# A change to a kernel

A Trainium2 kernel in Tile. Each change is traced through the code before it is run; then its result is given, and at the end why.

## The inputs

From the reference program:

~~~python
D_MODEL = 1024
BATCH = 1
SEQ = 512
DEPTH = 2
GRID_W = 64
N_MIXERS = 4
GROUP_WIDTH = D_MODEL // N_MIXERS
HEAD_DIM = 64
Q_BLOCK = 128
EPS = 1e-6
NA_HEADS = GROUP_WIDTH // HEAD_DIM
NA_WIN_ROWS = 8
NA_WIN_COLS = 16
DIFF_HEADS = GROUP_WIDTH // HEAD_DIM
DIFF_QK_DIM = HEAD_DIM // 2
DIFF_V_DIM = HEAD_DIM
GQA_HEADS = GROUP_WIDTH // HEAD_DIM
GQA_KV_HEADS = GQA_HEADS // 2
ROPE_THETA = 10000.0
MLA_HEADS = GROUP_WIDTH // HEAD_DIM
MLA_Q_LORA = GROUP_WIDTH
MLA_KV_LORA = GROUP_WIDTH // 2
MLA_NOPE_DIM = HEAD_DIM
MLA_ROPE_DIM = HEAD_DIM // 2
MLA_V_DIM = HEAD_DIM
D_FF = -(-8 * D_MODEL // (3 * 256)) * 256
IN_SIZES = (
    NA_HEADS * HEAD_DIM, NA_HEADS * HEAD_DIM, NA_HEADS * HEAD_DIM,
    DIFF_HEADS * 2 * DIFF_QK_DIM, DIFF_HEADS * 2 * DIFF_QK_DIM, DIFF_HEADS * DIFF_V_DIM,
    GQA_HEADS * HEAD_DIM, GQA_KV_HEADS * HEAD_DIM, GQA_KV_HEADS * HEAD_DIM,
    MLA_Q_LORA, MLA_KV_LORA, MLA_ROPE_DIM,
)
IN_WIDTH = sum(IN_SIZES)
def setup_inputs(seed: int = 0) -> dict:
    key = jax.random.key(seed)
    ks = jax.random.split(key, 21)
    def normal(k, shape, scale):
        return scale * jax.random.normal(k, shape, jnp.float32)
    def gain(k, shape):
        return 1.0 + normal(k, shape, 0.05)
    return {
        "x": normal(ks[0], (BATCH, SEQ, D_MODEL), 1.0),
        "pre_mix_norm": gain(ks[1], (DEPTH, D_MODEL)),
        "w_in": normal(ks[2], (DEPTH, D_MODEL, IN_WIDTH), D_MODEL ** -0.5),
        "na_rel_bias": normal(ks[3], (DEPTH, NA_HEADS, 2 * NA_WIN_ROWS - 1, 2 * NA_WIN_COLS - 1), 0.1),
        "diff_lambda_q1": normal(ks[4], (DEPTH, DIFF_QK_DIM), 0.1),
        "diff_lambda_k1": normal(ks[5], (DEPTH, DIFF_QK_DIM), 0.1),
        "diff_lambda_q2": normal(ks[6], (DEPTH, DIFF_QK_DIM), 0.1),
        "diff_lambda_k2": normal(ks[7], (DEPTH, DIFF_QK_DIM), 0.1),
        "diff_subln": gain(ks[8], (DEPTH, DIFF_V_DIM)),
        "gqa_q_norm": gain(ks[9], (DEPTH, HEAD_DIM)),
        "gqa_k_norm": gain(ks[10], (DEPTH, HEAD_DIM)),
        "mla_q_norm": gain(ks[11], (DEPTH, MLA_Q_LORA)),
        "mla_kv_norm": gain(ks[12], (DEPTH, MLA_KV_LORA)),
        "mla_w_uq": normal(ks[13], (DEPTH, MLA_Q_LORA, MLA_HEADS * (MLA_NOPE_DIM + MLA_ROPE_DIM)), MLA_Q_LORA ** -0.5),
        "mla_w_ukv": normal(ks[14], (DEPTH, MLA_KV_LORA, MLA_HEADS * (MLA_NOPE_DIM + MLA_V_DIM)), MLA_KV_LORA ** -0.5),
        "w_o": normal(ks[15], (DEPTH, MIX_WIDTH, D_MODEL), MIX_WIDTH ** -0.5),
        "post_mix_norm": gain(ks[16], (DEPTH, D_MODEL)),
        "pre_ffn_norm": gain(ks[17], (DEPTH, D_MODEL)),
        "ffn_w_gate_up": normal(ks[18], (DEPTH, D_MODEL, 2 * D_FF), D_MODEL ** -0.5),
        "ffn_w_down": normal(ks[19], (DEPTH, D_FF, D_MODEL), D_FF ** -0.5),
        "post_ffn_norm": gain(ks[20], (DEPTH, D_MODEL)),
    }
def setup_inputs(seed=0):
    import zlib
    import numpy as np
    out = dict(_drawn_inputs(seed))
    spreads = {}
    factors = {'na_rel_bias': 3.024,
     'diff_lambda_q2': 15.057,
     'gqa_q_norm': 8.0,
     'gqa_k_norm': 8.0,
     'mla_q_norm': 7.344,
     'mla_kv_norm': 4.343,
     'diff_lambda_q1': 2.822}
    for name, (base, spread) in spreads.items():
        noise = np.random.default_rng([zlib.crc32(name.encode()), seed]).standard_normal(out[name].shape)
        drawn = base * np.exp(spread * noise) if base else spread * noise
        out[name] = __import__('jax').numpy.asarray(drawn.astype(out[name].dtype))
    for name, factor in factors.items():
        out[name] = (out[name] * factor).astype(out[name].dtype)
    return out
~~~

## The kernel

This version passes the check below.

~~~python
import math
from contextlib import ExitStack
import concourse.bass as bass
import concourse.tile as tile
from concourse import mybir
from concourse.masks import make_identity
from concourse._compat import with_exitstack
F32 = mybir.dt.float32
F32R = mybir.dt.float32r
AF = mybir.ActivationFunctionType
ALU = mybir.AluOpType
AX = mybir.AxisListType
P = 128
S = 512
D = 1024
DEPTH = 2
EPS = 1e-6
NT = S // P
ND = D // P
NF = 2816 // P
CH = 1024
ATTN_SCALE = 64 ** -0.5
DIFF_SCALE = 32 ** -0.5
MLA_SCALE = 96 ** -0.5
@with_exitstack
def encoder_kernel(
    ctx: ExitStack,
    tc: tile.TileContext,
    x, win_f, win_v, win_g, win_m, wuq, wukv, wo, wgu, wdn, nrm, natab, alibi,
    gqw, mlw, subw, lamv, cosg, sing, cosk, sink, cosq, sinq, out,
):
    nc = tc.nc
    V, A, G, PE, SP = nc.vector, nc.scalar, nc.gpsimd, nc.tensor, nc.sync
    const = ctx.enter_context(tc.tile_pool(name="const", bufs=1))
    wp = ctx.enter_context(tc.tile_pool(name="wp", bufs=1))
    gp = ctx.enter_context(tc.tile_pool(name="gp", bufs=1))
    sm = ctx.enter_context(tc.tile_pool(name="sm", bufs=1))
    ps = ctx.enter_context(tc.tile_pool(name="ps", bufs=1, space=bass.MemoryType.PSUM))
    PSB = {"mm": 2, "sc": 3, "tp": 2, "av": 1}
    def bank(tag):
        return ps.tile([P, 512], F32, name=f"ps_{tag}", tag=tag, bufs=PSB[tag])
    def small(n, tag, bufs=8):
        return sm.tile([P, n], F32, name=tag, tag=tag, bufs=bufs)
    ident = const.tile([P, P], F32, name="ident")
    make_identity(nc, ident)
    mhalf = const.tile([P, 8], F32, name="mhalf")
    V.memset(mhalf, -0.5)
    bones = const.tile([P, 2], F32, name="bones")
    V.memset(bones, 0.0)
    V.memset(bones[0:64, 0:1], 1.0)
    V.memset(bones[64:128, 1:2], 1.0)
    cosg_t = const.tile([P, NT, 64], F32, name="cosg_t")
    sing_t = const.tile([P, NT, 64], F32, name="sing_t")
    cosk_t = const.tile([P, NT, 32], F32, name="cosk_t")
    sink_t = const.tile([P, NT, 32], F32, name="sink_t")
    xs = gp.tile([P, NT, D], F32, name="xs")
    for t in range(NT):
        SP.dma_start(xs[:, t, :], x[:, t, :])
    def load_norm(l, j):
        w = gp.tile([P, D], F32, name="nw", tag="nw", bufs=1)
        SP.dma_start(w, nrm[l, j])
        return w
    wcnt = [0]
    def load_w(src, n, lo_eng="v"):
        raw = wp.tile([P, CH], F32, name="raw", tag="raw", bufs=3)
        hi = wp.tile([P, CH], F32R, name="whi", tag="whi", bufs=4)
        lo = wp.tile([P, CH], F32R, name="wlo", tag="wlo", bufs=4)
        SP.dma_start(raw[:, :n], src)
        A.activation(hi[:, :n], raw[:, :n], AF.Copy)
        e = G if lo_eng == "g" else V
        e.tensor_tensor(lo[:, :n], raw[:, :n], hi[:, :n].bitcast(F32), ALU.subtract)
        return hi, lo
    def rstd_from(ss, n, inv):
        r = small(n, "rs")
        V.tensor_scalar(r, ss, inv, EPS, ALU.mult, ALU.add)
        o = small(n, "rstd")
        G.tensor_tensor(o, r, mhalf[:, :n], ALU.pow)
        return o
    def split(dst_hi, dst_lo, src, scale=None):
        if scale is None:
            A.activation(dst_hi, src, AF.Copy)
            V.tensor_tensor(dst_lo, src, dst_hi.bitcast(F32), ALU.subtract)
        else:
            A.activation(dst_hi, src, AF.Copy if isinstance(scale, float) else AF.Identity, scale=scale)
            V.scalar_tensor_tensor(dst_lo, src, scale, dst_hi.bitcast(F32), ALU.mult, ALU.subtract)
    def mm3(o, lh, ll, rh, rl, start, stop):
        PE.matmul(o, lh, rh, start=start, stop=False)
        PE.matmul(o, ll, rh, start=False, stop=False)
        PE.matmul(o, lh, rl, start=False, stop=stop)
    def prenorm_tile(t, w, hT_h, hT_l, wk):
        ss = small(1, "ss")
        junk = wk.tile([P, D], F32, name="junk", tag="junk", bufs=1)
        A.activation(junk, xs[:, t, :], AF.Square, accum_out=ss)
        r = rstd_from(ss, 1, 1.0 / D)
        xn = wk.tile([P, D], F32, name="xn", tag="xn", bufs=1)
        V.scalar_tensor_tensor(xn, xs[:, t, :], r, w, ALU.mult, ALU.mult)
        for g in range(2):
            tp = bank("tp")
            for j in range(4):
                d = 4 * g + j
                PE.transpose(tp[:, j * P:(j + 1) * P], xn[:, d * P:(d + 1) * P], ident)
            tv = tp.rearrange("p (j q) -> p j q", j=4)
            split(hT_h[:, 4 * g:4 * g + 4, t * P:(t + 1) * P],
                  hT_l[:, 4 * g:4 * g + 4, t * P:(t + 1) * P], tv)
    def postnorm_tile(t, halves, w, tmp):
        ss = small(2, "ss2")
        for h in range(2):
            junk = tmp()
            A.activation(junk, halves[h], AF.Square, accum_out=ss[:, h:h + 1])
        st = small(1, "sst")
        V.tensor_tensor(st, ss[:, 0:1], ss[:, 1:2], ALU.add)
        r = rstd_from(st, 1, 1.0 / D)
        for h in range(2):
            sl = slice(h * 512, (h + 1) * 512)
            u = tmp()
            V.scalar_tensor_tensor(u, halves[h], r, w[:, sl], ALU.mult, ALU.mult)
            V.tensor_tensor(xs[:, t, sl], xs[:, t, sl], u, ALU.add)
    def new_hT():
        h = gp.tile([P, ND, S], F32R, name="hT_h", tag="hT_h")
        lo = gp.tile([P, ND, S], F32R, name="hT_l", tag="hT_l")
        return h, lo
    SP.dma_start(cosg_t, cosg)
    SP.dma_start(sing_t, sing)
    SP.dma_start(cosk_t, cosk)
    SP.dma_start(sink_t, sink)
    def mixers(l, hT_h, hT_l, ap):
        done = set()
        def stk():
            return ap.tile([P, S], F32R, name="stk", tag="stk", bufs=14)
        def tmp():
            return ap.tile([P, S], F32, name="tmp", tag="tmp", bufs=2)
        def new_mix():
            return ap.tile([P, S], F32, name="mix", tag="mix", bufs=ND)
        def new_p():
            return ap.tile([P, S], F32, name="p", tag="p", bufs=8)
        def new_v():
            return ap.tile([P, NT, P], F32R, name="v", tag="v", bufs=8)
        def new_tab():
            return ap.tile([P, CH], F32, name="tab", tag="tab", bufs=2)
        def proj_feat(src):
            hi, lo = load_w(src, 1024, "g")
            o = bank("mm")
            for d in range(ND):
                sl = slice(d * P, (d + 1) * P)
                mm3(o, hi[:, sl], lo[:, sl], hT_h[:, d, :], hT_l[:, d, :], d == 0, d == ND - 1)
                if d % 2 == 1:
                    yield 1.3
            return o
        def load_tok(src, n):
            return [load_w(src[c], 2 * n, "g") for c in range(4)]
        def proj_tok(ws, n, t):
            o = bank("mm")
            for d in range(ND):
                hi, lo = ws[d // 2]
                sl = slice((d % 2) * n, (d % 2) * n + n)
                tt = slice(t * P, (t + 1) * P)
                mm3(o[:, :n], hT_h[:, d, tt], hT_l[:, d, tt], hi[:, sl], lo[:, sl], d == 0, d == ND - 1)
                if d % 2 == 1:
                    yield 1.3
            return o
        def hl(src, scale=None):
            h, lo = stk(), stk()
            split(h, lo, src, scale)
            return h, lo
        def cp(dst, src):
            SP.dma_start(dst.bitcast(F32), src.bitcast(F32))
        def put_v(tiles, t, src):
            for j, vt in enumerate(tiles):
                s_ = src[:, j * 64:(j + 1) * 64]
                A.activation(vt[:, t, 0:64], s_, AF.Copy)
                V.tensor_tensor(vt[:, t, 64:128], s_, vt[:, t, 0:64].bitcast(F32), ALU.subtract)
        def pair_q(o, scale):
            h, lo = hl(o, scale)
            qa, qb = stk(), stk()
            cp(qa[0:64, :], h[0:64, :])
            cp(qa[64:128, :], lo[0:64, :])
            cp(qb[0:64, :], h[64:128, :])
            cp(qb[64:128, :], lo[64:128, :])
            return qa, qb
        def pair_k(o):
            h, lo = hl(o)
            res = []
            for b in range(2):
                kh, kl = stk(), stk()
                for c in range(2):
                    cp(kh[c * 64:c * 64 + 64, :], h[b * 64:b * 64 + 64, :])
                    cp(kl[c * 64:c * 64 + 64, :], lo[b * 64:b * 64 + 64, :])
                res.append((kh, kl))
            return res
        lambda_init = 0.8 - 0.6 * math.exp(-0.3 * l)
        lv = tmp()
        SP.dma_start(lv[:, 0:P], lamv[l])
        lm = small(64, "lm", 1)
        V.tensor_tensor(lm[:, 0:32], lv[:, 0:32], lv[:, 32:64], ALU.mult)
        V.tensor_tensor(lm[:, 32:64], lv[:, 64:96], lv[:, 96:128], ALU.mult)
        ls = small(2, "ls", 1)
        V.tensor_reduce(ls, lm.rearrange("p (a b) -> p a b", a=2), AX.X, ALU.add)
        le = small(2, "le", 1)
        A.activation(le, ls, AF.Exp)
        nlam = small(1, "nlam", 1)
        V.tensor_tensor(nlam, le[:, 1:2], le[:, 0:1], ALU.subtract)
        V.tensor_scalar(nlam, nlam, -lambda_init, None, ALU.add)
        sw = small(1, "sw", 1)
        SP.dma_start(sw, subw[l])
        V.tensor_scalar(sw, sw, 1.0 - lambda_init, None, ALU.mult)
        gw = ap.tile([P, P], F32, name="gw", tag="gw", bufs=1)
        SP.dma_start(gw, gqw[l])
        mw = small(3, "mw", 1)
        SP.dma_start(mw, mlw[l])
        vts = [None] * ND * 2
        Q = {}
        K = {}
        def proj_stream():
            def diff_stacks(pr):
                o = yield from proj_feat(win_f[l, 2 * pr])
                h, lo = hl(o, DIFF_SCALE)
                qs = []
                for j in range(4):
                    q = stk()
                    for c, s_ in enumerate((h, h, lo, lo)):
                        cp(q[32 * c:32 * c + 32, :], s_[32 * j:32 * j + 32, :])
                    qs.append(q)
                o = yield from proj_feat(win_f[l, 2 * pr + 1])
                h, lo = hl(o)
                ks = []
                for j in range(4):
                    k = stk()
                    for c, s_ in enumerate((h, lo, h, lo)):
                        cp(k[32 * c:32 * c + 32, :], s_[32 * j:32 * j + 32, :])
                    ks.append(k)
                for hh in range(2):
                    Q["df", 2 * pr + hh] = qs[2 * hh:2 * hh + 2]
                    K["df", 2 * pr + hh] = ks[2 * hh:2 * hh + 2]
                done.add(f"df{pr}")
            yield from diff_stacks(0)
            ws = load_tok(win_v[l], 512)
            for j in range(8):
                vts[j] = new_v()
            for t in range(NT):
                o = yield from proj_tok(ws, 512, t)
                put_v(vts[0:8], t, o)
            done.add("v")
            yield from diff_stacks(1)
            for pr in range(2):
                o = yield from proj_feat(win_f[l, 4 + 2 * pr])
                qs = pair_q(o, ATTN_SCALE)
                o = yield from proj_feat(win_f[l, 5 + 2 * pr])
                ks = pair_k(o)
                for hh in range(2):
                    Q["na", 2 * pr + hh] = qs[hh]
                    K["na", 2 * pr + hh] = ks[hh]
                done.add(f"na{pr}")
            ws = load_tok(win_m[l], 416)
            kr = tmp().rearrange("p (t c) -> p t c", t=NT)
            G.memset(kr[:, :, 0:64], 0.0)
            cn = [new_mix().rearrange("p (t c) -> p t c", t=NT) for _ in range(3)]
            for t in range(NT):
                o = yield from proj_tok(ws, 416, t)
                jk = tmp()
                ss = small(2, "mss")
                A.activation(jk[:, 0:256], o[:, 0:256], AF.Square, accum_out=ss[:, 0:1])
                A.activation(jk[:, 256:384], o[:, 256:384], AF.Square, accum_out=ss[:, 1:2])
                V.tensor_scalar(ss[:, 0:1], ss[:, 0:1], 0.5, None, ALU.mult)
                r = rstd_from(ss, 2, 1.0 / 128)
                for j in range(3):
                    V.tensor_scalar(cn[j][:, t, :], o[:, j * P:(j + 1) * P], r[:, j // 2:j // 2 + 1], None, ALU.mult)
                ks_ = small(32, "kst", 2)
                V.tensor_tensor(kr[:, t, 64:96], o[:, 384:416], cosk_t[:, t, :], ALU.mult)
                V.tensor_tensor(ks_[:, 0:16], o[:, 400:416], sink_t[:, t, 0:16], ALU.mult)
                V.tensor_tensor(ks_[:, 16:32], o[:, 384:400], sink_t[:, t, 16:32], ALU.mult)
                V.tensor_tensor(kr[:, t, 64:96], kr[:, t, 64:96], ks_, ALU.add)
            cT = []
            for j in range(3):
                tp = bank("tp")
                for t in range(NT):
                    PE.transpose(tp[:, t * P:(t + 1) * P], cn[j][:, t, :], ident)
                h, lo = stk(), stk()
                split(h, lo, tp, mw[:, j:j + 1])
                cT.append((h, lo))
                yield 0.5
            tp = bank("tp")
            for t in range(NT):
                PE.transpose(tp[0:96, t * P:(t + 1) * P], kr[:, t, 0:96], ident)
            krs = stk()
            split(krs[64:96, :], krs[96:128, :], tp[64:96, :])
            uh, ul = load_w(wuq[l], 1024, "g")
            kh_, kl_ = load_w(wukv[l], 512, "g")
            yield 0.5
            def proj_q(m):
                o = bank("mm")
                for j in range(2):
                    sl = slice((j * 4 + m) * P, (j * 4 + m + 1) * P)
                    mm3(o, uh[:, sl], ul[:, sl], cT[j][0], cT[j][1], j == 0, j == 1)
                return o
            co, si = new_mix(), new_mix()
            SP.dma_start(co, cosq)
            SP.dma_start(si, sinq)
            o1 = proj_q(2)
            o2 = proj_q(3)
            V.scalar_tensor_tensor(co, o1, MLA_SCALE, co, ALU.mult, ALU.mult)
            V.scalar_tensor_tensor(si, o2, MLA_SCALE, si, ALU.mult, ALU.mult)
            V.tensor_tensor(co, co, si, ALU.add)
            yield 2.6
            qr = hl(co)
            for j in range(4):
                vts[12 + j] = new_v()
            for t in range(NT):
                o = bank("mm")
                tt = slice(t * P, (t + 1) * P)
                mm3(o[:, :256], cT[2][0][:, tt], cT[2][1][:, tt], kh_[:, 256:512], kl_[:, 256:512], True, True)
                put_v(vts[12:16], t, o)
                yield 0.35
            for pr in range(2):
                qn = hl(proj_q(pr), MLA_SCALE)
                o = bank("mm")
                sl = slice(pr * P, (pr + 1) * P)
                mm3(o, kh_[:, sl], kl_[:, sl], cT[2][0], cT[2][1], True, True)
                kn = hl(o)
                for hh in range(2):
                    b = slice(64 * hh, 64 * hh + 64)
                    b2 = slice(64 * pr + 32 * hh, 64 * pr + 32 * hh + 32)
                    s4 = [stk() for _ in range(4)]
                    for i in range(2):
                        cp(s4[i][0:64, :], qn[i][b, :])
                        cp(s4[i][64:96, :], qr[i][b2, :])
                        cp(s4[2 + i][0:64, :], kn[i][b, :])
                        cp(s4[2 + i][64:96, :], krs[64 + 32 * i:96 + 32 * i, :])
                    Q["ml", 2 * pr + hh] = s4[0:2]
                    K["ml", 2 * pr + hh] = s4[2:4]
                done.add(f"ml{pr}")
                yield 2.0
            ws = load_tok(win_g[l], 512)
            for j in range(2):
                vts[8 + j] = new_v()
            qk = [new_mix().rearrange("p (t c) -> p t c", t=NT) for _ in range(3)]
            for t in range(NT):
                o = yield from proj_tok(ws, 512, t)
                jk = tmp()
                A.activation(jk[:, 0:384], o[:, 0:384], AF.Square)
                ss = small(6, "gss")
                V.tensor_reduce(ss, jk[:, 0:384].rearrange("p (a b) -> p a b", a=6), AX.X, ALU.add)
                r = rstd_from(ss, 6, 1.0 / 64)
                nf = tmp()[:, 0:384]
                n = nf.rearrange("p (a b) -> p a b", a=6)
                V.tensor_tensor(n, o[:, 0:384].rearrange("p (a b) -> p a b", a=6),
                                r.rearrange("p (a b) -> p a b", b=1).broadcast_to([P, 6, 64]), ALU.mult)
                put_v(vts[8:10], t, o[:, 384:512])
                for a, b, c in ((0, 4, 0), (4, 6, 64)):
                    wb = gw[:, c:c + 64].rearrange("p (a b) -> p a b", a=1).broadcast_to([P, b - a, 64])
                    G.tensor_tensor(n[:, a:b, :], n[:, a:b, :], wb, ALU.mult)
                for j in range(3):
                    cb = cosg_t[:, t, :].rearrange("p (a b) -> p a b", a=1).broadcast_to([P, 2, 64])
                    G.tensor_tensor(qk[j][:, t, :].rearrange("p (a b) -> p a b", a=2), n[:, 2 * j:2 * j + 2, :], cb, ALU.mult)
                rt = tmp()[:, 0:384].rearrange("p (a b) -> p a b", a=6)
                for a in range(2):
                    for b in range(2):
                        d0 = a * 32 + b * 16
                        s0 = a * 32 + (1 - b) * 16
                        sb_ = sing_t[:, t, d0:d0 + 16].rearrange("p (a b) -> p a b", a=1).broadcast_to([P, 6, 16])
                        V.tensor_tensor(rt[:, :, d0:d0 + 16], n[:, :, s0:s0 + 16], sb_, ALU.mult)
                for j in range(3):
                    dst = qk[j][:, t, :].rearrange("p (a b) -> p a b", a=2)
                    V.tensor_tensor(dst, dst, rt[:, 2 * j:2 * j + 2, :], ALU.add)
            def tposed(j):
                tp = bank("tp")
                for t in range(NT):
                    PE.transpose(tp[:, t * P:(t + 1) * P], qk[j][:, t, :], ident)
                return tp
            ks = pair_k(tposed(2))
            yield 0.5
            for pr in range(2):
                qs = pair_q(tposed(pr), ATTN_SCALE)
                for hh in range(2):
                    Q["gq", 2 * pr + hh] = qs[hh]
                    K["gq", 2 * pr + hh] = ks[pr]
                done.add(f"gq{pr}")
                yield 0.5
        stream = proj_stream()
        def pump(us):
            while us > 0:
                try:
                    us -= next(stream)
                except StopIteration:
                    return
        def need(key):
            while key not in done:
                next(stream)
        def softmax_raw(o, bias, dst):
            if bias is None:
                nm = small(1, "nm")
                V.tensor_reduce(nm, o, AX.X, ALU.max, negate=True)
                src = o
            else:
                src = ap.tile([P, S], F32, name="s", tag="s", bufs=2)
                mx = small(1, "mx")
                V.tensor_tensor_reduce(src, o, bias, 1.0, -3.0e38, ALU.add, ALU.max, accum_out=mx)
                nm = small(1, "nm")
                V.tensor_scalar(nm, mx, -1.0, None, ALU.mult)
            den = small(1, "den")
            A.activation(dst, src, AF.Exp, bias=nm, accum_out=den)
            r = small(1, "rden")
            V.reciprocal(r, den)
            return r
        def soft_step(hd, qt):
            kind, i = hd["key"]
            q, k = Q[hd["key"]], K[hd["key"]]
            tt = slice(qt * P, (qt + 1) * P)
            p1 = new_p()
            hd["p"].append(p1)
            if kind == "df":
                p2 = ap.tile([P, S], F32, name="p2", tag="p2", bufs=1)
                rs = []
                for s_, p in ((0, p1), (1, p2)):
                    o = bank("sc")
                    PE.matmul(o, q[s_][:, tt], k[s_], start=True, stop=True)
                    rs.append(softmax_raw(o, hd["tab"][:, 384 - P * qt:896 - P * qt], p))
                lr = small(1, "lr")
                V.tensor_tensor(lr, rs[1], nlam, ALU.mult)
                G.tensor_scalar(p2, p2, lr, 1.0, ALU.mult, ALU.mult)
                V.scalar_tensor_tensor(p1, p1, rs[0], p2, ALU.mult, ALU.add)
                return
            o = bank("sc")
            b = None
            if kind == "ml":
                mm3(o, q[0][0:96, tt], q[1][0:96, tt], k[0][0:96, :], k[1][0:96, :], True, True)
            else:
                PE.matmul(o, q[:, tt], k[0], start=True, stop=False)
                PE.matmul(o, q[:, tt], k[1], start=False, stop=True)
                if kind == "na":
                    b = hd["tab"][:, (7 - 2 * qt) * 64:(7 - 2 * qt) * 64 + S]
            r = softmax_raw(o, b, p1)
            G.tensor_scalar(p1, p1, r, 1.0, ALU.mult, ALU.mult)
        def tp_step(hd, kt):
            tp = bank("tp")
            for qt in range(NT):
                PE.transpose(tp[:, qt * P:(qt + 1) * P], hd["p"][qt][:, kt * P:(kt + 1) * P], ident)
            ph = ap.tile([P, S], F32R, name="pTh", tag="pTh", bufs=2)
            pl = ap.tile([P, S], F32R, name="pTl", tag="pTl", bufs=2)
            split(ph, pl, tp)
            hd["pT"].append((ph, pl))
        def av_step(hd, kt):
            if kt == 0:
                hd["av"] = bank("av")
            ph, pl = hd["pT"][kt]
            PE.matmul(hd["av"], hd["v"][:, kt, :], ph, start=(kt == 0), stop=False)
            PE.matmul(hd["av"], hd["v"][:, kt, :], pl, start=False, stop=(kt == NT - 1))
        def fin_step(hd):
            up = ap.tile([64, S], F32, name="avu", tag="avu", bufs=1)
            A.activation(up, hd["av"][64:128, :], AF.Copy)
            hf = hd["half"] * 64
            V.tensor_tensor(mix[hd["e"]][hf:hf + 64, :], hd["av"][0:64, :], up, ALU.add)
            if hd["key"][0] == "df" and hd["half"] == 1:
                subln(mix[hd["e"]])
        def subln(m):
            sq = tmp()
            A.activation(sq, m, AF.Square)
            o = bank("tp")
            for qt in range(NT):
                PE.matmul(o[:, 2 * qt:2 * qt + 2], sq[:, qt * P:(qt + 1) * P], bones, start=True, stop=True)
            r = rstd_from(o[:, 0:8], 8, 1.0 / 64)
            rv = tmp()
            V.tensor_copy(rv.rearrange("p (a d) -> p a d", a=8),
                          r.rearrange("p (a b) -> p a b", b=1).broadcast_to([P, 8, 64]))
            o2 = bank("tp")
            for qt in range(NT):
                PE.transpose(o2[:, qt * P:(qt + 1) * P], rv[:, qt * P:(qt + 1) * P], ident)
            V.scalar_tensor_tensor(m, m, sw, o2, ALU.mult, ALU.mult)
        heads = []
        for kind, e0, v0, rate in (("df", 2, 4, 2.0), ("na", 0, 0, 1.6), ("ml", 6, 12, 1.3), ("gq", 4, 8, 0)):
            for i in range(4):
                heads.append(dict(key=(kind, i), e=e0 + i // 2, half=i % 2, p=[], pT=[], rate=rate,
                                  vi=v0 + (i // 2 if kind == "gq" else i)))
        mix = [None] * ND
        prev = prev2 = None
        for hd in heads + [None, None]:
            if hd is not None:
                kind, i = hd["key"]
                need(f"{kind}{i // 2}")
                if hd["half"] == 0:
                    mix[hd["e"]] = new_mix()
                if kind in ("df", "na"):
                    hd["tab"] = new_tab()
                    if kind == "df":
                        SP.dma_start(hd["tab"][:, :896], alibi[i])
                    else:
                        SP.dma_start(hd["tab"], natab[l, i])
            if prev is not None and prev["key"] == ("df", 0):
                need("v")
            for i in range(NT):
                if hd is not None:
                    soft_step(hd, i)
                if prev2 is not None and i == 0:
                    av_step(prev2, NT - 1)
                    fin_step(prev2)
                if prev is not None:
                    if i == 0:
                        prev["v"] = vts[prev["vi"]]
                    tp_step(prev, i)
                    if i > 0:
                        av_step(prev, i - 1)
                if hd is not None:
                    pump(5.0 if prev is None else hd["rate"])
            prev2, prev = prev, hd
        return mix, new_p
    E_ORDER = [2, 3, 0, 1, 6, 7, 4, 5]
    def out_proj(l, mix, tmp):
        w = load_norm(l, 1)
        mh, ml = new_hT()
        for e in E_ORDER:
            A.activation(mh[:, e, :], mix[e], AF.Copy)
            G.tensor_tensor(ml[:, e, :], mix[e], mh[:, e, :].bitcast(F32), ALU.subtract)
        y0 = [tmp() for _ in range(NT)]
        for h in range(2):
            ws = [load_w(wo[l, h, c], 1024) for c in range(4)]
            for t in range(NT):
                o = bank("mm")
                tt = slice(t * P, (t + 1) * P)
                for i, e in enumerate(E_ORDER):
                    hi, lo = ws[i // 2]
                    sl = slice((i % 2) * 512, (i % 2) * 512 + 512)
                    mm3(o, mh[:, e, tt], ml[:, e, tt], hi[:, sl], lo[:, sl], i == 0, i == ND - 1)
                if h == 0:
                    A.activation(y0[t], o, AF.Copy)
                else:
                    postnorm_tile(t, [y0[t], o], w, tmp)
    def ffn(l, fp):
        w = load_norm(l, 2)
        hT_h, hT_l = new_hT()
        for t in range(NT):
            prenorm_tile(t, w, hT_h, hT_l, fp)
        ah = fp.tile([P, NF, S], F32R, name="ah", tag="ah", bufs=1)
        al = fp.tile([P, NF, S], F32R, name="al", tag="al", bufs=1)
        for f in range(NF):
            o2 = []
            for j, tag in ((0, "mm"), (1, "sc")):
                hi, lo = load_w(wgu[l, f, j], 1024)
                o = bank(tag)
                for d in range(ND):
                    sl = slice(d * P, (d + 1) * P)
                    mm3(o, hi[:, sl], lo[:, sl], hT_h[:, d, :], hT_l[:, d, :], d == 0, d == ND - 1)
                o2.append(o)
            sg = fp.tile([P, S], F32, name="sg", tag="sg", bufs=2)
            A.activation(sg, o2[0], AF.Silu)
            V.tensor_tensor(sg, sg, o2[1], ALU.mult)
            A.activation(ah[:, f, :], sg, AF.Copy)
            G.tensor_tensor(al[:, f, :], sg, ah[:, f, :].bitcast(F32), ALU.subtract)
        w = load_norm(l, 3)
        acc = [[bank("tp"), bank("tp")], [bank("av"), bank("sc")], [bank("sc"), bank("sc")], [bank("mm"), bank("mm")]]
        LAST = 4
        def dn(f, t, wt):
            hi, lo = wt
            tt = slice(t * P, (t + 1) * P)
            for h in range(2):
                sl = slice(h * 512, (h + 1) * 512)
                mm3(acc[t][h], ah[:, f, tt], al[:, f, tt], hi[:, sl], lo[:, sl], f == 0, f == NF - 1)
        for f in range(NF - LAST):
            wt = load_w(wdn[l, f], 1024)
            for t in range(NT):
                dn(f, t, wt)
        wts = [load_w(wdn[l, f], 1024) for f in range(NF - LAST, NF)]
        for t in range(NT):
            for i in range(LAST):
                dn(NF - LAST + i, t, wts[i])
            postnorm_tile(t, acc[t], w, lambda: fp.tile([P, S], F32, name="pu", tag="pu", bufs=2))
            if l == DEPTH - 1:
                SP.dma_start(out[t * P:(t + 1) * P, :], xs[:, t, :])
    for l in range(DEPTH):
        with tc.tile_pool(name=f"pn{l}", bufs=1) as pn:
            w = load_norm(l, 0)
            hT_h, hT_l = new_hT()
            for t in range(NT):
                prenorm_tile(t, w, hT_h, hT_l, pn)
        with tc.tile_pool(name=f"ap{l}", bufs=1) as ap:
            mix, tmp = mixers(l, hT_h, hT_l, ap)
            out_proj(l, mix, tmp)
        with tc.tile_pool(name=f"fp{l}", bufs=1) as fp:
            ffn(l, fp)
_INS = ["x", "win_f", "win_v", "win_g", "win_m", "wuq", "wukv", "wo", "wgu", "wdn", "nrm", "natab", "alibi",
        "gqw", "mlw", "subw", "lamv", "cosg", "sing", "cosk", "sink", "cosq", "sinq"]
_OUTS = [((512, 1024), "float32")]
def _rope_tables(pos, d):
    import numpy as np
    inv = (np.float32(10000.0) ** (-np.arange(0, d, 2, dtype=np.float32) / np.float32(d))).astype(np.float32)
    ang = pos.astype(np.float32)[:, None] * inv[None, :]
    c, s = np.cos(ang), np.sin(ang)
    return np.concatenate([c, c], 1), np.concatenate([-s, s], 1)
def _layout(inp):
    import numpy as np
    a = {k: np.asarray(v) for k, v in inp.items()}
    r = {}
    r["x"] = a["x"].reshape(NT, P, D).transpose(1, 0, 2)
    wi = a["w_in"].reshape(DEPTH, ND, P, 2464)
    def feat(c0):
        return wi[:, :, :, c0:c0 + P].transpose(0, 2, 1, 3).reshape(DEPTH, P, ND * P)
    def tok(cols):
        w = wi[:, :, :, cols]
        n = w.shape[-1]
        return w.reshape(DEPTH, 4, 2, P, n).transpose(0, 1, 3, 2, 4).reshape(DEPTH, 4, P, 2 * n)
    r["win_f"] = np.stack([feat(c) for c in (768, 1024, 896, 1152, 0, 256, 128, 384)], 1)
    r["win_v"] = tok(np.r_[512:768, 1280:1536])
    r["win_g"] = tok(np.r_[1536:2048])
    r["win_m"] = tok(np.r_[2048:2464])
    cols = [h * 96 + np.arange(64) for h in range(4)]
    cols += [h * 96 + 64 + np.arange(32) for h in range(4)]
    cols += [h * 96 + 64 + np.r_[16:32, 0:16] for h in range(4)]
    r["wuq"] = a["mla_w_uq"][:, :, np.concatenate(cols)].reshape(DEPTH, 2, P, 512).transpose(0, 2, 1, 3).reshape(DEPTH, P, 1024)
    cols = [h * 128 + np.arange(64) for h in range(4)] + [h * 128 + 64 + np.arange(64) for h in range(4)]
    r["wukv"] = a["mla_w_ukv"][:, :, np.concatenate(cols)]
    order = [2, 3, 0, 1, 6, 7, 4, 5]
    w = a["w_o"].reshape(DEPTH, ND, P, 2, 512)[:, order]
    r["wo"] = w.reshape(DEPTH, 4, 2, P, 2, 512).transpose(0, 4, 1, 3, 2, 5).reshape(DEPTH, 2, 4, P, 1024)
    w = a["ffn_w_gate_up"].reshape(DEPTH, ND, P, 2, NF, P)
    r["wgu"] = w.transpose(0, 4, 3, 2, 1, 5).reshape(DEPTH, NF, 2, P, ND * P)
    r["wdn"] = a["ffn_w_down"].reshape(DEPTH, NF, P, D)
    n = np.stack([a["pre_mix_norm"], a["post_mix_norm"], a["pre_ffn_norm"], a["post_ffn_norm"]], 1)
    r["nrm"] = np.broadcast_to(n[:, :, None, :], (DEPTH, 4, P, D))
    rb = a["na_rel_bias"]
    c = np.arange(64)
    c2 = np.arange(64)
    st = np.clip(c - 8, 0, 48)[:, None]
    inw = (c2[None, :] >= st) & (c2[None, :] < st + 16)
    idx = np.where(inw, c2[None, :] - c[:, None] + 15, 31)
    rbp = np.concatenate([rb, np.full(rb.shape[:-1] + (1,), -1.0e30, np.float32)], -1)
    t = rbp[:, :, :, idx].transpose(0, 1, 3, 2, 4).reshape(DEPTH, 4, 64, 960)
    nt = np.zeros((DEPTH, 4, P, 1024), np.float32)
    nt[:, :, :64, :960] = t
    nt[:, :, 64:, 64:] = t
    r["natab"] = nt
    j = np.arange(896)[None, :] - 384
    dist = np.abs(np.arange(P)[:, None] - j).astype(np.float32)
    slopes = np.asarray([2.0 ** (-8.0 * (i + 1) / 4) for i in range(4)], np.float32)
    r["alibi"] = -slopes[:, None, None] * dist[None]
    g = np.concatenate([a["gqa_q_norm"], a["gqa_k_norm"]], 1)
    r["gqw"] = np.broadcast_to(g[:, None, :], (DEPTH, P, P))
    r["mlw"] = np.concatenate([a["mla_q_norm"].reshape(DEPTH, 2, P), a["mla_kv_norm"][:, None]], 1).transpose(0, 2, 1)
    r["subw"] = np.tile(a["diff_subln"], (1, 2))[:, :, None]
    lv = np.concatenate([a["diff_lambda_q1"], a["diff_lambda_k1"], a["diff_lambda_q2"], a["diff_lambda_k2"]], 1)
    r["lamv"] = np.broadcast_to(lv[:, None, :], (DEPTH, P, P))
    pos = np.arange(S)
    cr, sr = _rope_tables(pos // 64, 32)
    cc, sc = _rope_tables(pos % 64, 32)
    tk = lambda v: v.reshape(NT, P, -1).transpose(1, 0, 2)
    r["cosg"] = tk(np.concatenate([cr, cc], 1))
    r["sing"] = tk(np.concatenate([sr, sc], 1))
    cp_, sp_ = _rope_tables(pos, 32)
    r["cosk"], r["sink"] = tk(cp_), tk(sp_)
    r["cosq"], r["sinq"] = np.tile(cp_.T, (4, 1)), np.tile(sp_.T, (4, 1))
    return r
def kernel(**inputs):
    import numpy as _np
    import concourse.bacc as _bacc
    import concourse.tile as _tile
    from concourse import mybir as _mybir
    from concourse.bass_utils import run_bass_kernel_spmd as _run
    laid = _layout(inputs)
    nc = _bacc.Bacc("TRN2", target_bir_lowering=False, num_devices=1)
    arrays, args = {}, []
    for name in _INS:
        a = _np.ascontiguousarray(laid[name], dtype=_np.float32)
        arrays[f"in_{name}_dram"] = a
        args.append(nc.dram_tensor(f"in_{name}_dram", a.shape, _mybir.dt.from_np(a.dtype), kind="ExternalInput").ap())
    for i, (shape, dtype) in enumerate(_OUTS):
        dt = _mybir.dt.from_np(_np.dtype(dtype))
        args.append(nc.dram_tensor(f"out_{i}_dram", shape, dt, kind="ExternalOutput").ap())
    with _tile.TileContext(nc) as tc:
        encoder_kernel(tc, *args)
    r = _run(nc, [arrays], core_ids=[0])
    return r.results[0]["out_0_dram"].reshape(1, 512, 1024)
~~~

## The check

Each version is built for the chip and then run in the instruction-level simulator with its race detector on. The run must end, and the outputs must be finite and agree with the reference within bounds. A version can fail by a data race, a semaphore race, a deadlock, NaN or inf, wrong values, a read of memory that it has not written, or a refusal by the build. The simulator fills memory that was never written with NaN and refuses most reads of bytes that still belong to an earlier tile. Tile gives a tile its slot at its first write; tiles of one tag take their slots in the order in which the code first writes them, while other ready work may be reordered; a deadlock over slots is found when the kernel is built.

## Change 1, to the kernel above

~~~diff
--- before.py
+++ after.py
@@ -56,13 +56,12 @@
     xs = gp.tile([P, NT, D], F32, name="xs")
     for t in range(NT):
         SP.dma_start(xs[:, t, :], x[:, t, :])
-    def load_norm(l, j):
-        w = gp.tile([P, D], F32, name="nw", tag="nw", bufs=1)
+    def load_norm(l, j, w):
         SP.dma_start(w, nrm[l, j])
         return w
     wcnt = [0]
     def load_w(src, n, lo_eng="v"):
-        raw = wp.tile([P, CH], F32, name="raw", tag="raw", bufs=3)
+        raw = wp.tile([P, CH], F32, name="raw", tag="raw", bufs=2)
         hi = wp.tile([P, CH], F32R, name="whi", tag="whi", bufs=4)
         lo = wp.tile([P, CH], F32R, name="wlo", tag="wlo", bufs=4)
         SP.dma_start(raw[:, :n], src)
@@ -126,7 +125,7 @@
     def mixers(l, hT_h, hT_l, ap):
         done = set()
         def stk():
-            return ap.tile([P, S], F32R, name="stk", tag="stk", bufs=14)
+            return ap.tile([P, S], F32R, name="stk", tag="stk", bufs=18)
         def tmp():
             return ap.tile([P, S], F32, name="tmp", tag="tmp", bufs=2)
         def new_mix():
@@ -232,7 +231,6 @@
                     Q["df", 2 * pr + hh] = qs[2 * hh:2 * hh + 2]
                     K["df", 2 * pr + hh] = ks[2 * hh:2 * hh + 2]
                 done.add(f"df{pr}")
-            yield from diff_stacks(0)
             ws = load_tok(win_v[l], 512)
             for j in range(8):
                 vts[j] = new_v()
@@ -240,16 +238,8 @@
                 o = yield from proj_tok(ws, 512, t)
                 put_v(vts[0:8], t, o)
             done.add("v")
+            yield from diff_stacks(0)
             yield from diff_stacks(1)
-            for pr in range(2):
-                o = yield from proj_feat(win_f[l, 4 + 2 * pr])
-                qs = pair_q(o, ATTN_SCALE)
-                o = yield from proj_feat(win_f[l, 5 + 2 * pr])
-                ks = pair_k(o)
-                for hh in range(2):
-                    Q["na", 2 * pr + hh] = qs[hh]
-                    K["na", 2 * pr + hh] = ks[hh]
-                done.add(f"na{pr}")
             ws = load_tok(win_m[l], 416)
             kr = tmp().rearrange("p (t c) -> p t c", t=NT)
             G.memset(kr[:, :, 0:64], 0.0)
@@ -269,6 +259,15 @@
                 V.tensor_tensor(ks_[:, 0:16], o[:, 400:416], sink_t[:, t, 0:16], ALU.mult)
                 V.tensor_tensor(ks_[:, 16:32], o[:, 384:400], sink_t[:, t, 16:32], ALU.mult)
                 V.tensor_tensor(kr[:, t, 64:96], kr[:, t, 64:96], ks_, ALU.add)
+            for pr in range(2):
+                o = yield from proj_feat(win_f[l, 4 + 2 * pr])
+                qs = pair_q(o, ATTN_SCALE)
+                o = yield from proj_feat(win_f[l, 5 + 2 * pr])
+                ks = pair_k(o)
+                for hh in range(2):
+                    Q["na", 2 * pr + hh] = qs[hh]
+                    K["na", 2 * pr + hh] = ks[hh]
+                done.add(f"na{pr}")
             cT = []
             for j in range(3):
                 tp = bank("tp")
@@ -281,7 +280,7 @@
             tp = bank("tp")
             for t in range(NT):
                 PE.transpose(tp[0:96, t * P:(t + 1) * P], kr[:, t, 0:96], ident)
-            krs = stk()
+            krs = new_mix().bitcast(F32R)
             split(krs[64:96, :], krs[96:128, :], tp[64:96, :])
             uh, ul = load_w(wuq[l], 1024, "g")
             kh_, kl_ = load_w(wukv[l], 512, "g")
@@ -292,7 +291,7 @@
                     sl = slice((j * 4 + m) * P, (j * 4 + m + 1) * P)
                     mm3(o, uh[:, sl], ul[:, sl], cT[j][0], cT[j][1], j == 0, j == 1)
                 return o
-            co, si = new_mix(), new_mix()
+            co, si = tmp(), tmp()
             SP.dma_start(co, cosq)
             SP.dma_start(si, sinq)
             o1 = proj_q(2)
@@ -301,7 +300,8 @@
             V.scalar_tensor_tensor(si, o2, MLA_SCALE, si, ALU.mult, ALU.mult)
             V.tensor_tensor(co, co, si, ALU.add)
             yield 2.6
-            qr = hl(co)
+            qr = (new_mix().bitcast(F32R), new_mix().bitcast(F32R))
+            split(qr[0], qr[1], co)
             for j in range(4):
                 vts[12 + j] = new_v()
             for t in range(NT):
@@ -310,29 +310,40 @@
                 mm3(o[:, :256], cT[2][0][:, tt], cT[2][1][:, tt], kh_[:, 256:512], kl_[:, 256:512], True, True)
                 put_v(vts[12:16], t, o)
                 yield 0.35
-            for pr in range(2):
-                qn = hl(proj_q(pr), MLA_SCALE)
+            st = [[None] * 4 for _ in range(4)]
+            def ml_q(pr):
+                o = proj_q(pr)
+                for h in (2 * pr, 2 * pr + 1):
+                    st[h][0], st[h][1] = stk(), stk()
+                    hf = 64 * (h % 2)
+                    split(st[h][0][0:64, :], st[h][1][0:64, :], o[hf:hf + 64, :], MLA_SCALE)
+                    for i in range(2):
+                        cp(st[h][i][64:96, :], qr[i][32 * h:32 * h + 32, :])
+                    Q["ml", h] = st[h][0:2]
+            def ml_k(pr):
                 o = bank("mm")
                 sl = slice(pr * P, (pr + 1) * P)
                 mm3(o, kh_[:, sl], kl_[:, sl], cT[2][0], cT[2][1], True, True)
-                kn = hl(o)
-                for hh in range(2):
-                    b = slice(64 * hh, 64 * hh + 64)
-                    b2 = slice(64 * pr + 32 * hh, 64 * pr + 32 * hh + 32)
-                    s4 = [stk() for _ in range(4)]
+                for h in (2 * pr, 2 * pr + 1):
+                    st[h][2], st[h][3] = stk(), stk()
+                    hf = 64 * (h % 2)
+                    split(st[h][2][0:64, :], st[h][3][0:64, :], o[hf:hf + 64, :])
                     for i in range(2):
-                        cp(s4[i][0:64, :], qn[i][b, :])
-                        cp(s4[i][64:96, :], qr[i][b2, :])
-                        cp(s4[2 + i][0:64, :], kn[i][b, :])
-                        cp(s4[2 + i][64:96, :], krs[64 + 32 * i:96 + 32 * i, :])
-                    Q["ml", 2 * pr + hh] = s4[0:2]
-                    K["ml", 2 * pr + hh] = s4[2:4]
+                        cp(st[h][2 + i][64:96, :], krs[64 + 32 * i:96 + 32 * i, :])
+                    K["ml", h] = st[h][2:4]
                 done.add(f"ml{pr}")
-                yield 2.0
+            for pr in range(2):
+                ml_q(pr)
+                yield 1.3
+                ml_k(pr)
+                yield 0.65
+            while ("na", 3) not in done:
+                yield None
             ws = load_tok(win_g[l], 512)
             for j in range(2):
                 vts[8 + j] = new_v()
-            qk = [new_mix().rearrange("p (t c) -> p t c", t=NT) for _ in range(3)]
+            qa_, qb_ = new_tab(), new_tab()
+            qk = [v_.rearrange("p (t c) -> p t c", t=NT) for v_ in (qa_[:, 0:S], qa_[:, S:2 * S], qb_[:, 0:S])]
             for t in range(NT):
                 o = yield from proj_tok(ws, 512, t)
                 jk = tmp()
@@ -378,10 +389,10 @@
         stream = proj_stream()
         def pump(us):
             while us > 0:
-                try:
-                    us -= next(stream)
-                except StopIteration:
+                c = next(stream, None)
+                if c is None:
                     return
+                us -= c
         def need(key):
             while key not in done:
                 next(stream)
@@ -475,6 +486,7 @@
         for hd in heads + [None, None]:
             if hd is not None:
                 kind, i = hd["key"]
+                done.add(hd["key"])
                 need(f"{kind}{i // 2}")
                 if hd["half"] == 0:
                     mix[hd["e"]] = new_mix()
@@ -484,8 +496,6 @@
                         SP.dma_start(hd["tab"][:, :896], alibi[i])
                     else:
                         SP.dma_start(hd["tab"], natab[l, i])
-            if prev is not None and prev["key"] == ("df", 0):
-                need("v")
             for i in range(NT):
                 if hd is not None:
                     soft_step(hd, i)
@@ -501,10 +511,10 @@
                 if hd is not None:
                     pump(5.0 if prev is None else hd["rate"])
             prev2, prev = prev, hd
-        return mix, new_p
+        return mix, new_p, new_tab()
     E_ORDER = [2, 3, 0, 1, 6, 7, 4, 5]
-    def out_proj(l, mix, tmp):
-        w = load_norm(l, 1)
+    def out_proj(l, mix, tmp, w):
+        w = load_norm(l, 1, w)
         mh, ml = new_hT()
         for e in E_ORDER:
             A.activation(mh[:, e, :], mix[e], AF.Copy)
@@ -524,33 +534,48 @@
                 else:
                     postnorm_tile(t, [y0[t], o], w, tmp)
     def ffn(l, fp):
-        w = load_norm(l, 2)
+        w = load_norm(l, 2, fp.tile([P, D], F32, name="nw", tag="nw", bufs=1))
         hT_h, hT_l = new_hT()
         for t in range(NT):
             prenorm_tile(t, w, hT_h, hT_l, fp)
         ah = fp.tile([P, NF, S], F32R, name="ah", tag="ah", bufs=1)
         al = fp.tile([P, NF, S], F32R, name="al", tag="al", bufs=1)
+        def gu_mm(o, wt, c0, c1):
+            hi, lo = wt
+            for d in range(ND):
+                sl = slice(d * P, (d + 1) * P)
+                mm3(o[:, c0:c1], hi[:, sl], lo[:, sl], hT_h[:, d, c0:c1], hT_l[:, d, c0:c1], d == 0, d == ND - 1)
+        first = []
+        for f in range(2):
+            for j, tag in ((0, "mm"), (1, "sc")):
+                wt = load_w(wgu[l, f, j], 1024)
+                o = bank(tag)
+                gu_mm(o, wt, 0, 256)
+                first.append((o, wt))
+        for o, wt in first:
+            gu_mm(o, wt, 256, 512)
         for f in range(NF):
-            o2 = []
-            for j, tag in ((0, "mm"), (1, "sc")):
-                hi, lo = load_w(wgu[l, f, j], 1024)
-                o = bank(tag)
-                for d in range(ND):
-                    sl = slice(d * P, (d + 1) * P)
-                    mm3(o, hi[:, sl], lo[:, sl], hT_h[:, d, :], hT_l[:, d, :], d == 0, d == ND - 1)
-                o2.append(o)
+            if f < 2:
+                o2 = [first[2 * f][0], first[2 * f + 1][0]]
+            else:
+                o2 = []
+                for j, tag in ((0, "mm"), (1, "sc")):
+                    wt = load_w(wgu[l, f, j], 1024)
+                    o = bank(tag)
+                    gu_mm(o, wt, 0, S)
+                    o2.append(o)
             sg = fp.tile([P, S], F32, name="sg", tag="sg", bufs=2)
             A.activation(sg, o2[0], AF.Silu)
             V.tensor_tensor(sg, sg, o2[1], ALU.mult)
             A.activation(ah[:, f, :], sg, AF.Copy)
             G.tensor_tensor(al[:, f, :], sg, ah[:, f, :].bitcast(F32), ALU.subtract)
-        w = load_norm(l, 3)
+        w = load_norm(l, 3, fp.tile([P, D], F32, name="nw", tag="nw", bufs=1))
         acc = [[bank("tp"), bank("tp")], [bank("av"), bank("sc")], [bank("sc"), bank("sc")], [bank("mm"), bank("mm")]]
         LAST = 4
-        def dn(f, t, wt):
+        def dn(f, t, wt, hs=(0, 1)):
             hi, lo = wt
             tt = slice(t * P, (t + 1) * P)
-            for h in range(2):
+            for h in hs:
                 sl = slice(h * 512, (h + 1) * 512)
                 mm3(acc[t][h], ah[:, f, tt], al[:, f, tt], hi[:, sl], lo[:, sl], f == 0, f == NF - 1)
         for f in range(NF - LAST):
@@ -559,20 +584,21 @@
                 dn(f, t, wt)
         wts = [load_w(wdn[l, f], 1024) for f in range(NF - LAST, NF)]
         for t in range(NT):
-            for i in range(LAST):
-                dn(NF - LAST + i, t, wts[i])
+            for h in range(2):
+                for i in range(LAST):
+                    dn(NF - LAST + i, t, wts[i], (h,))
             postnorm_tile(t, acc[t], w, lambda: fp.tile([P, S], F32, name="pu", tag="pu", bufs=2))
             if l == DEPTH - 1:
                 SP.dma_start(out[t * P:(t + 1) * P, :], xs[:, t, :])
     for l in range(DEPTH):
         with tc.tile_pool(name=f"pn{l}", bufs=1) as pn:
-            w = load_norm(l, 0)
+            w = load_norm(l, 0, pn.tile([P, D], F32, name="nw", tag="nw", bufs=1))
             hT_h, hT_l = new_hT()
             for t in range(NT):
                 prenorm_tile(t, w, hT_h, hT_l, pn)
         with tc.tile_pool(name=f"ap{l}", bufs=1) as ap:
-            mix, tmp = mixers(l, hT_h, hT_l, ap)
-            out_proj(l, mix, tmp)
+            mix, tmp, w = mixers(l, hT_h, hT_l, ap)
+            out_proj(l, mix, tmp, w)
         with tc.tile_pool(name=f"fp{l}", bufs=1) as fp:
             ffn(l, fp)
 _INS = ["x", "win_f", "win_v", "win_g", "win_m", "wuq", "wukv", "wo", "wgu", "wdn", "nrm", "natab", "alibi",
~~~

### Trace

1. The diff, hunk by hunk.
 - `load_norm` takes its tile as an argument; the `gp` tag "nw" is gone.
 - `raw` goes from 3 to 2 bufs, `stk` from 14 to 18.
 - The stream is reordered: v, df0, df1, win_m tokens, na0, na1, cT.
 - `krs` and `qr` move to tag "mix"; `co`/`si` move to "tmp" (bufs 2).
 - `ml_q`/`ml_k` split straight from PSUM into the stacks.
 - The stream yields `None` until `("na", 3)` is in `done`; `qk` lives in two "tab" tiles.
 - `pump` handles `None`; `need("v")` is removed; `mixers` also returns a tab tile as the norm weight.
 - FFN: the first four gate/up banks are filled in column halves; `dn` takes `hs`; "nw" moves to `fp` and `pn`.

2. Space, in bytes per partition. Old: gp 53248 + wp 45056 = 98304; ap = stk 28672, tmp 4096, mix 16384, p 16384, v 16384, tab 8192, gw 512, s 4096, p2 2048, pTh/pTl 8192, avu 2048 = 107008; sum 205312. New: gp 49152 + wp 40960 = 90112, ap 107008 + 8192 = 115200; sum 205312, identical. For fp: 106496 + 4096 = 110592, plus 90112 = 200704, below the old 204800. The const and sm pools do not change, so space closes.

3. Stream position against heads. `need("df0")` ends one yield into df1. Head 0 pumps 5.0 four times, 4 yields each: df1 finishes and two tokens of win_m pass. Head 1 (2.0, 2 yields per pump) finishes the tokens. Head 2 passes na0 and head 3 passes na1; head 3's last pump also emits cT0 and cT1. Head 4 (1.6) emits cT2, krs, co/si, qr, v12–15, `ml_q(0)`, `ml_k(0)`, `ml_q(1)`, `ml_k(1)`, then `None`.

4. Do 18 stk slots suffice before head 4? df0 holds 8. df1: 8 + 4 queries + h, lo + 4 keys = 18. na0 queries are emitted after heads 0 and 1 have been issued: 8 + 4 = 12, keys peak at 16. na1, with head 3's 4 stacks and na0's 6: 10 + 4 = 14, then 12 + 6 = 18. cT0 comes after head 3's last `soft_step`. cT in full: na 12 + 6 = 18. It fits exactly.

5. Can `ml_q(0)` deadlock? It writes four stacks while 18 are held. `("na", 0)` frees 3; the fourth needs `("na", 1)`, issued later, in head 5. That head needs q/k already written, sc banks, p, s and tab. None of them comes from a blocked ml instruction, so its work is ready and may pass. Afterwards cT 6 + ml 4 + na 6 = 16; `ml_k(0)` needs `("na", 2)` freed, giving 17. With `("na", 3)` freed as well there are 14, and `ml_q(1)` fits at 18. Its `proj_q(1)` is the last reader of cT0 and cT1, so 14 remain, and `ml_k(1)` reaches 18. The order is feasible with no cycle.

6. Do other tags close a cycle there? v12–15 need df values freed; the last goes at `av_step(prev2, NT - 1)` in head 5, which depends on p, tp, pT and the av bank only. The mm banks held by `put_v` or `ml_q` are not used by softmax, tp or av steps. wuq and wukv hold two of four whi/wlo slots; win_g is loaded in head 7 and waits for `ml_k(1)` at worst, which waits on na softmaxes and, through its mm bank, on that av step.

7. Tag "tmp", two slots. `kr` is now held across na0 and na1. `subln` in head 3 takes `sq`, whose last readers are the `bones` matmuls, and `rv` is written from their result; one slot is enough. `kr` dies at its transposes, before `co` and `si`. `si` dies at the add and `co` at the `qr` split, whose destinations are mix tiles. The head 5 `subln` follows in tag order and needs nothing that waits on it.

8. Tag "mix", 8 slots: cn 3 plus e2 and e3, then krs 1, qr 2, e2, e3, e0, e1 = 7. krs and qr die with the ml copies, and all 8 finals fit.

9. Tag "tab", two slots: order is na2, na3, `qa_`, `qb_`, w. `qb_` waits for na3's softmaxes, which read only their table and finished stacks. GpSimd's `p1` scaling for na3 is ready independently of the `qk[2]` write. w is first written after the qk tiles are read, and is 1024 wide, equal to D.

10. Could `need` spin on `None`? `need("ml0")` is satisfied in head 4; by `need("gq0")`, `("na", 3)` has been in `done` since head 7. `pump` returns on `None`. gq tokens take 8 + 4 + 4 yields in heads 7–9. In head 10 stk holds ml 8; `pair_k` peaks at 14, the first `pair_q` at 16, the second at 18. It closes.

11. Operands of the new splits. For odd h, `o[64:128]` in PSUM goes to `st[h][0][0:64]`: a ScalarE shift as `fin_step` already makes. VectorE then takes in0 from PSUM partition 64 and in1 from SBUF partition 0. The Trainium skill's VectorE page states that the start-partition refusal compares SBUF inputs, and there is one here. One PSUM tensor input is also within the rule. Rows 64:96 come from `qr[i][32*h:...]`, equal to the old `64*pr + 32*hh`, and rows 96:128 are never read. The wuq and wukv columns hold head pairs of 64, so `hf` picks the right head.

12. FFN halves. `gu_mm(o, wt, 0, 256)` completes its group, then columns 256:512 start with `start=True` in the same bank. The skill's PSUM page says `first_mm` clears bits over the bank and not data; columns 0:256 are finished, so nothing is lost. Four whi/wlo pairs are held and four slots exist; mm 2 and sc 2 banks are used. First trip f=0 and f=1 take `first[0..3]`; f=2 allocates anew; f=21 is the same.

13. `dn` with `(h,)`: for each t and h, f runs 18 to 21 and only 21 stops. Every bank sees each f once, whichever half goes first. The second "nw" load waits for the prenorm readers of the first, and its own readers come only in `postnorm_tile`.

14. Removing `need("v")`: v is now produced before df0, and `vts[prev["vi"]]` for 4–7 exists before head 0. `krs` is written at rows 64:128 and read only there.

15. Weighing: no failure was met. The riskiest access is the stk rotation around `ml_q(0)`, exactly full at 18; it closes because `soft_step` of the na heads reads only stacks already written. Next is the mixed PSUM/SBUF start partition in `ml_q`, closed by the SBUF-only rule. The forecast is a pass.

Verdict before the run: it passes the check (chance of passing: 82 in 100).

### Result

The version passed the check.

## Why change 1 passed

A near version deadlocked:

~~~text
DeadlockException: Deadlock detected!
Tile hT_h_3358 (needed by I-3360, InstActivation from kernel.py::513) is waiting for a slot of tag 'hT_h' (without tag= or offset=, a tile's tag is its name) of pool 'gp' (bufs=1); all of that tag's slots are held by hT_h_99.
Tile whi_2162 (needed by I-2165, InstActivation from kernel.py::68) is waiting for a slot of tag 'whi' (without tag= or offset=, a tile's tag is its name) of pool 'wp' (bufs=4); all of that tag's slots are held by whi_1688, whi_1694, whi_2150, whi_2156.
[cut]
~~~

From that version to this one (the hunks that bear on the fault; 3 others are left out):

~~~diff
--- before.py
+++ after.py
@@ -310,24 +311,31 @@
                 put_v(vts[12:16], t, o)
                 yield 0.35
-            def ml_pair(pr):
-                st = [[stk() for _ in range(4)] for _ in range(2)]
+            st = [[None] * 4 for _ in range(4)]
+            def ml_q(pr):
                 o = proj_q(pr)
-                for hh in range(2):
-                    split(st[hh][0][0:64, :], st[hh][1][0:64, :], o[64 * hh:64 * hh + 64, :], MLA_SCALE)
-                yield 1.3
+                for h in (2 * pr, 2 * pr + 1):
+                    st[h][0], st[h][1] = stk(), stk()
+                    hf = 64 * (h % 2)
+                    split(st[h][0][0:64, :], st[h][1][0:64, :], o[hf:hf + 64, :], MLA_SCALE)
+                    for i in range(2):
+                        cp(st[h][i][64:96, :], qr[i][32 * h:32 * h + 32, :])
+                    Q["ml", h] = st[h][0:2]
+            def ml_k(pr):
                 o = bank("mm")
                 sl = slice(pr * P, (pr + 1) * P)
                 mm3(o, kh_[:, sl], kl_[:, sl], cT[2][0], cT[2][1], True, True)
-                for hh in range(2):
-                    split(st[hh][2][0:64, :], st[hh][3][0:64, :], o[64 * hh:64 * hh + 64, :])
-                    b2 = slice(64 * pr + 32 * hh, 64 * pr + 32 * hh + 32)
+                for h in (2 * pr, 2 * pr + 1):
+                    st[h][2], st[h][3] = stk(), stk()
+                    hf = 64 * (h % 2)
+                    split(st[h][2][0:64, :], st[h][3][0:64, :], o[hf:hf + 64, :])
                     for i in range(2):
-                        cp(st[hh][i][64:96, :], qr[i][b2, :])
-                        cp(st[hh][2 + i][64:96, :], krs[64 + 32 * i:96 + 32 * i, :])
-                    Q["ml", 2 * pr + hh] = st[hh][0:2]
-                    K["ml", 2 * pr + hh] = st[hh][2:4]
+                        cp(st[h][2 + i][64:96, :], krs[64 + 32 * i:96 + 32 * i, :])
+                    K["ml", h] = st[h][2:4]
                 done.add(f"ml{pr}")
+            for pr in range(2):
+                ml_q(pr)
+                yield 1.3
+                ml_k(pr)
                 yield 0.65
-            yield from ml_pair(0)
             while ("na", 3) not in done:
                 yield None
@@ -365,5 +373,4 @@
                     dst = qk[j][:, t, :].rearrange("p (a b) -> p a b", a=2)
                     V.tensor_tensor(dst, dst, rt[:, 2 * j:2 * j + 2, :], ALU.add)
-            yield from ml_pair(1)
             def tposed(j):
                 tp = bank("tp")
~~~

The easiest place to break is tag `whi`/`wlo`, four slots. `load_w(wuq[l], ...)` and `load_w(wukv[l], ...)` hold two of them until `proj_q(1)` and the key matmul of pair 1 have read them. `load_tok(win_g[l], 512)` wants four more, and every `proj_tok` reads all four chunks. This version emits `ml_q(pr)` and `ml_k(pr)` for both pairs before `ws = load_tok(win_g[l], 512)`, so the two old tiles are free once those reads are done.

The near version ran `yield from ml_pair(1)` after the win_g token loop. The message lists four holders of `whi`: `whi_1688` and `whi_1694` are likely wuq and wukv, `whi_2150` and `whi_2156` the first two win_g chunks. `whi_2162`, likely the third, waits for a release that comes only after `ml_pair(1)`. Its place behind tokens that need `whi_2162` closes the cycle. `hT_h_3358`, likely `mh` in `out_proj`, waits behind it, since the win_g projection still has to read `hT_h_99`.

The order comes from the check's text: tiles of one tag are first written in code order; the message shows the `whi` slots still held, and here, for these weights, a slot frees only after its last reader. Moving `krs` and `qr` off `stk` saves three slots there; the printed part of the message does not name that tag. What those moves alone prevent is not run.

The trace in hindsight. The forecast was right. Step 6 decided it: wuq and wukv hold two of four slots, and win_g waits for `ml_k(1)` at worst. Steps 4 and 5 recount correctly: df1 peaks at 18, cT at 12 + 6 = 18, then 16, 17, 14, 18, 14, 18. The byte sums of step 2 hold (205312 both ways, 200704 for fp). Step 15 ranked the `stk` rotation as riskiest, while the printed part of the near version's message names `whi` and `hT_h` and not `stk`. The pass settles the builder's view of slot order in steps 5 to 10 and acceptance of the PSUM/SBUF operands of step 11; it settles nothing about the chip.

To carry over. When a projection is moved across a group of weight loads that share its tag, count the slots still held by weights whose last reader comes later, and check that the group fits beside them.
